# A change to a kernel

A Trainium2 kernel in Tile. Each change is traced through the code before it is run; then its result is given, and at the end why.

## The inputs

From the reference program:

~~~python
D_MODEL = 1024
BATCH = 1
SEQ = 1024
DEPTH = 1
DEC_BATCH = 8
DEC_SEQ = 4
PAST_LEN = 8192
PAGE_SIZE = 128
A_WIDTH = D_MODEL // 2
A_GROUPS = 4
A_GROUP_DIM = A_WIDTH // A_GROUPS
CHUNK = 128
B_HEADS = 8
HEAD_DIM = 64
B_WIDTH = B_HEADS * HEAD_DIM
KV_HEADS = 2
GQA = B_HEADS // KV_HEADS
BLOCK = 64
N_SELECT = 16
WINDOW = 512
CMP_HIDDEN = HEAD_DIM
N_KV_SLOTS = 6
N_PAGED_SLOTS = 4
QBLOCK = 128
D_FF = ((8 * D_MODEL // 3) + 127) // 128 * 128
CONV_W = 3
EPS = 1e-6
NEG = -1e30
FORCE_SCORE = 1e4
PAD_POS = -(2 ** 30)
KV_COLS = N_KV_SLOTS * KV_HEADS * HEAD_DIM
IN_COLS = 2 * A_WIDTH + B_WIDTH + KV_COLS + 3 * B_HEADS + 2 * D_MODEL
SPLIT_IDX = (2 * A_WIDTH, 2 * A_WIDTH + B_WIDTH, 2 * A_WIDTH + B_WIDTH + KV_COLS,
             2 * A_WIDTH + B_WIDTH + KV_COLS + 3 * B_HEADS)
kernel_name = "hybrid_gmlp_nsa_convffn_adaln_step"
~~~

The reference program's inputs, by name, type and shape:

~~~text
x_prompt: float32 [1, 1024, 1024]
x_sample: float32 [8, 4, 1024]
cache_kv: float32 [1, 640, 128, 4, 2, 64]
state_kv_win: float32 [1, 8, 512, 2, 2, 64]
state_ffn_conv: float32 [1, 8, 2, 5632]
page_table: int32 [8, 64]
c_prompt: float32 [1, 1024]
c_sample: float32 [8, 1024]
w_ada: float32 [1, 1024, 6144]
b_ada: float32 [1, 6144]
g_norm1: float32 [1, 1024]
w_in: float32 [1, 1024, 4376]
ln_v_g: float32 [1, 512]
ln_v_b: float32 [1, 512]
w_spatial: float32 [1, 4, 128, 128]
b_spatial: float32 [1, 4, 128]
cmp_pe: float32 [1, 2, 64, 64]
cmp_w1: float32 [1, 2, 64, 64, 64]
cmp_b1: float32 [1, 2, 64]
cmp_w2: float32 [1, 2, 64, 64]
cmp_b2: float32 [1, 2, 64]
w_branch_a: float32 [1, 512, 1024]
w_branch_b: float32 [1, 512, 1024]
w_out: float32 [1, 1024, 1024]
g_norm2: float32 [1, 1024]
w_up: float32 [1, 1024, 5632]
w_conv: float32 [1, 3, 5632]
b_conv: float32 [1, 5632]
w_down: float32 [1, 2816, 1024]
g_final: float32 [1024]
~~~

## The kernel

This version passes the check below. Parts that the changes do not touch are left out, as marked.

~~~python
from contextlib import ExitStack
import concourse.bass as bass
import concourse.tile as tile
from concourse import mybir
F32 = mybir.dt.float32
F32R = mybir.dt.float32r
BF = mybir.dt.bfloat16
I32 = mybir.dt.int32
AF = mybir.ActivationFunctionType
OP = mybir.AluOpType
AX = mybir.AxisListType
PSUM = bass.MemoryType.PSUM
R = 1056
NP = 1024
CH = ((0, 384), (384, 768), (768, 1056))
HR, HB = 528, 264
EPS = 1e-6
NEG = -1e30
AHEAD = 2
US = 2265
S2, S3 = 4, 2
EARLY = 8
TILES = (4, 5, 1, 6, 0, 7, 2, 3)
YP = (0, 1, 3, 5, 7), (2, 5)
VD = (0, 2, 4, 6, 8)
SCALE = {1: "dppd", 2: "ppddppdd"}
THIRD = (0, 1)
PAIRS = (0, 4, 1, 5, 2, 6, 3, 7) + tuple(range(8, 22))
class TP:
    count = 0
    def __init__(self, pool):
        self.pool = pool
    def __call__(self, shape, dt=F32, tag=None, bufs=None):
        TP.count += 1
        kw = {"name": f"t{TP.count}"}
        if tag is not None:
            kw["tag"] = tag
            kw["bufs"] = bufs
        return self.pool.tile(shape, dt, **kw)
    def release(self):
        self.pool.release()
def step_kernel(tc, A):
    nc = tc.nc
    sync, act, dve, pool, pe = nc.sync, nc.scalar, nc.vector, nc.gpsimd, nc.tensor
    spent = [0]
    def mm(out, lhsT, rhs, start, stop, skip=False):
        m, n = lhsT.shape[-1], rhs.shape[-1] if len(rhs.shape) == 2 else rhs.shape[-1] * rhs.shape[-2]
        spent[0] += n * m * 4 / 128 if lhsT.dtype == F32 else n
        return pe.matmul(out, lhsT, rhs, start=start, stop=stop, skip_group_check=skip)
    def turned_by(out, x):
        spent[0] += 240
        return pe.transpose(out, x, ident)
    def behind(ins):
        queue = ExitStack()
        for i in ins:
            queue.enter_context(tc.issue_after(i.ins))
        return queue
    def new_pool(name, side=None):
        kw = {} if side is None else {"side": side}
        return TP(tc.alloc_tile_pool(name=name, bufs=1, reuse_waits="tile", **kw))
    dram = TP(tc.alloc_tile_pool(name="dram", bufs=1, space=bass.MemoryType.DRAM))
    def psum_pool(n):
        return TP(tc.alloc_tile_pool(name=f"psum{n}", bufs=1, reuse_waits="tile", space=PSUM))
    psum = psum_pool(0)
    def pA():
        return psum([128, 512], F32, "A", 4)
    def pT():
        return psum([128, 512], F32, "T", 2)
    def pU():
        return psum([128, 512], F32, "U", 2)
    def pD():
        return psum([128, 2, 512], F32, "D", 2)
    def pM():
        return psum([128, 512], F32, "M", 4)
    C = new_pool("consts")
    C2 = new_pool("consts2", "right")
    S = new_pool("slots")
    NS = 24
    def slot(dt=F32):
        return S([128, R], dt, "S", NS)
# ... lines 81 to 111 left out
    def tmpi(shape, dt=F32):
        p, n = shape
        if room[0] % R + n > R:
            room[0] += -room[0] % R
        at = room[0]
        room[0] += n
        t = scratch[at // R][0:p, at % R:at % R + n]
        return t if dt == F32 else t.bitcast(dt)
    pi = tmpi([128, 1], I32)
    pool.iota(pi, pattern=[[0, 1]], base=0, channel_multiplier=1)
    ci = tmpi([128, 128], I32)
    pool.iota(ci, pattern=[[1, 128]], base=0, channel_multiplier=0)
    def part(shift, mask):
        a = tmpi([128, 1], I32)
        dve.tensor_scalar(a, pi, shift, mask, op0=OP.logical_shift_right, op1=OP.bitwise_and)
        f = tmpi([128, 1])
        dve.tensor_copy(f, a)
        return f
    def col(shift, mask, n=128):
        a = tmpi([128, n], I32)
        dve.tensor_scalar(a, ci[:, 0:n], shift, mask, op0=OP.logical_shift_right, op1=OP.bitwise_and)
        f = tmpi([128, n])
        dve.tensor_copy(f, a)
        return f
    p_t, p_b4, p_g, p_h = part(2, 3), part(5, 3), part(0, 3), part(4, 1)
    p_raw, p_q = part(0, 127), part(2, 31)
    c_q, c_j = col(2, 31), col(0, 3)
    grp = C2([128, 128])
    dve.tensor_scalar(grp, c_q, p_q, None, op0=OP.is_equal)
# ... lines 141 to 156 left out
    dve.tensor_scalar(old_win, old_win, -1.0, -NEG, op0=OP.add, op1=OP.mult)
    c_b4, c_t = col(5, 3), col(2, 3)
    c_bt = tmpi([128, 128])
    dve.tensor_scalar(c_bt, c_b4, 4.0, None, op0=OP.mult)
# ... lines 161 to 166 left out
    head01 = C2([128, 8])
    c_raw = col(0, 127)
    dve.tensor_scalar(head01, c_raw[:, 0:8], p_head, None, op0=OP.is_equal)
    tri32 = C2([128, 32])
# ... lines 171 to 174 left out
    W = new_pool("weights", "right")
    wq, RAWS = sync, 4
    R1 = new_pool("r1", "right")
    R0 = new_pool("r0")
    hblk = R1([32, 2, 64])
    pool.memset(hblk, 1.0)
    pool.affine_select(out=hblk, in_=hblk, pattern=[[-16, 2], [0, 64]], compare_op=OP.is_ge,
                       fill=0.0, base=0, channel_multiplier=1)
    pool.affine_select(out=hblk, in_=hblk, pattern=[[16, 2], [0, 64]], compare_op=OP.is_ge,
                       fill=0.0, base=15, channel_multiplier=-1)
    cT = R0([128, 8, 9])
    sync.dma_start(cT, A["cT"])
    X = R0([128, 8, R])
    xs = [X[:, k] for k in range(8)]
    def x_load(c):
        a, b = CH[c]
        for k in (0, 4):
            sync.dma_start(X[:, k:k + 4, a:b], A["xT"][k:k + 4, :, a:b].rearrange("k p r -> p k r"))
    x_load(0)
    bada = C2([128, 48])
# ... lines 195 to 198 left out
    dve.memset(sc, 0.0)
    th = R0([128, 8, 9])
    act.activation(th, cT, AF.Tanh, scale=0.5)
    dve.tensor_scalar(th, th, 0.5, 0.5, op0=OP.mult, op1=OP.add)
    dve.tensor_tensor(sc[:, :, 0:9], th, cT, op=OP.mult)
    mod = C([128, 48, 9])
    WP = 524
    def ada_load(ch, raw, per, queue):
        tiles = []
        for p0 in range(0, 8, per):
            t = raw()
            queue.dma_start(t, A["w_ada"][ch][:, p0 * 512:(p0 + per) * 512])
            tiles.append(t)
        return tiles
    def ada_chunk(ch, tiles, per, own, bank, bank2):
        ps = bank()
# ... lines 215 to 221 left out
        pt = bank2()
        v = pt[:, 0:64].rearrange("p (f c) -> p f c", c=16)
        for f in range(4):
            mm(v[:, f, 0:9], modev[:, f * 128:(f + 1) * 128], rep[:, 0:9], True, True)
        dve.tensor_tensor(mod[:, ch * 4:ch * 4 + 4], v[:, :, 0:9],
                          bada[:, ch * 4:ch * 4 + 4, None].to_broadcast([128, 4, 9]), op=OP.add)
    def mod_scale(which, norm, f=0, n=8):
        m = C([128, n, 9])
        dve.tensor_scalar(m, mod[:, which * 8 + f:which * 8 + f + n], 1.0, None, op0=OP.add)
        dve.tensor_tensor(m, m, g123[:, norm, f:f + n, None].to_broadcast([128, n, 9]), op=OP.mult)
        return m
    def row_sums(pv, ts):
        w = ts[0].shape[1]
        for i in range(-(-w // 128)):
            n = min(128, w - 128 * i)
            for k, t in enumerate(ts):
                m = mm(pv[0:n, i:i + 1], t[:, 128 * i:128 * i + n], ones, k == 0, k == len(ts) - 1)
        return m
    def rstd_rows(acc, a, b, pv=None):
# ... lines 241 to 255 left out
        for i in range(nt):
            n = min(128, w - 128 * i)
            m2 = pe.transpose(pr[:, 128 * i:128 * i + n], y[0:n, i:i + 1].to_broadcast([n, 128]), ident[0:n, 0:n])
        return pr[:, 0:w], m1, m2
    roots = []
    def newton_rsqrt(v, n):
        y = C([128, n], F32, f"rs_y{n}", 3)
        t = C([128, n], F32, f"rs_t{n}", 3)
        act.activation(t, v, AF.Sqrt)
        dve.reciprocal(y, t)
        dve.tensor_tensor(t, y, v, op=OP.mult)
        dve.scalar_tensor_tensor(t, t, -0.5, y, op0=OP.mult, op1=OP.mult)
        roots.append(dve.scalar_tensor_tensor(y, t, 1.5, y, op0=OP.add, op1=OP.mult))
        return y
    def modulate(t, f, scale, shift, a, b, eng=dve):
        e = min(b, NP) - a
        act.activation(t[:, 0:e], t[:, 0:e], AF.Identity, scale=scale[:, f, 0:1], bias=shift[:, f, 0:1])
        if b > NP:
            ts = t[:, e:b - a].rearrange("p (b t) -> p b t", t=4)
            eng.tensor_tensor(ts, ts, scale[:, f, 1:9, None].to_broadcast([128, 8, 4]), op=OP.mult)
            eng.tensor_tensor(ts, ts, shift[:, f, 1:9, None].to_broadcast([128, 8, 4]), op=OP.add)
    def split(t, hi, lo):
        act.copy(hi, t)
        dve.tensor_tensor(lo, t, hi.bitcast(F32), op=OP.subtract)
    RB = R0([128, R])
    def x_stats(c):
        a, b = CH[c]
        sq = [R0([128, 384], F32, "sq", 8)[:, 0:b - a] for k in range(8)]
        for k in range(8):
            act.activation(sq[k], xs[k][:, a:b], AF.Square)
            if k:
                dve.tensor_tensor(sq[0], sq[0], sq[k], op=OP.add)
        pv = pT()
        row_sums(pv, sq[0:1])
        act.copy(RB[:, a:b], rstd_rows(None, a, b, pv)[0])
    def x_mult(c):
        a, b = CH[c]
        for k in range(8):
            (pool if k % 3 == 2 else dve).tensor_tensor(xs[k][:, a:b], xs[k][:, a:b], RB[:, a:b], op=OP.mult)
    def wload(src, n):
        raw = W([128, WP], F32, "raw", RAWS)[:, 0:n]
        wq.dma_start(raw, src)
        hi = W([128, WP], F32R, "hi", 4)[:, 0:n]
        lo = W([128, WP], F32R, "lo", 4)[:, 0:n]
        split(raw, hi, lo)
        return hi, lo
    def rows_weights(ch):
        return [wload(A["w_rows"][ch][:, p0 * 262:(p0 + 2) * 262], 524) for p0 in range(0, 8, 2)]
    half = lambda: slot()[:, 0:1024]
    def ada_early(chunks):
        for ch in chunks:
            for _ in ada_chunk(ch, early[ch], 2, lambda: slot()[:, 0:512], pU, pT):
                pass
    early = {ch: ada_load(ch, half, 2, sync) for ch in (2, 3)}
    wr = rows_weights(2)
    for c in (1, 2):
        x_load(c)
    early |= {ch: ada_load(ch, half, 2, sync) for ch in (0, 1)}
    x_stats(0)
    x_mult(0)
    ada_early((2, 3))
    for c in (1, 2):
        x_stats(c)
        x_mult(c)
    ptab = C2([8, 64], I32)
    act.dma_start(ptab, A["pt"])
    dve.tensor_scalar(ptab, ptab, 0, 639, op0=OP.max, op1=OP.min)
    w1s = [slot() for _ in range(4)]
    for i in range(4):
        sync.dma_start(w1s[i][:, 0:1024], A["w1"][:, i * 8:(i + 1) * 8].rearrange("p d c -> p (d c)"))
    pec = R1([128, 32, 2])
    act.dma_start(pec, A["pe"])
    w2 = C2([128, 2, 64])
    dve.memset(w2, 0.0)
    for s in range(2):
        act.dma_start(w2[64 * s:64 * s + 64, s], A["w2"][64 * s:64 * s + 64])
    b1 = C2([128, 1])
    act.dma_start(b1, A["b1"])
    b2k = C2([128, 1])
    for h in range(2):
        act.dma_start(b2k[64 * h:64 * h + 64], A["b2"][0:64])
    b2v = C2([128, 2, 64])
    act.dma_start(b2v, bass.AP(tensor=A["b2"].tensor, offset=A["b2"].offset + 64, ap=[[0, 128], [0, 2], [1, 64]]))
    wq = act
    A1 = [mod_scale(1, 0, f, 4) for f in (0, 4)]
    B1 = mod[:, 0:8]
    hh = [slot(F32R) for _ in range(8)]
    hl = [slot(F32R) for _ in range(8)]
    def scaled_tile(k, a, b):
        t, hi = xs[k][:, a:b], hh[k][:, a:b]
        col = A1[k // 4][:, k % 4, 0:1]
        act.activation(hi, t, AF.Copy, scale=col)
        dve.scalar_tensor_tensor(hl[k][:, a:b], t, col, hi.bitcast(F32), op0=OP.mult, op1=OP.subtract)
    def h_tile(k, a, b):
        t = xs[k][:, a:b]
        e = min(b, NP) - a
        if k % 3 == 1:
            act.activation(t[:, 0:e], t[:, 0:e], AF.Identity, scale=A1[k // 4][:, k % 4, 0:1], bias=B1[:, k, 0:1])
        else:
            dve.tensor_scalar(t[:, 0:e], t[:, 0:e], A1[k // 4][:, k % 4, 0:1], B1[:, k, 0:1], op0=OP.mult, op1=OP.add)
        if b > NP:
            ts = t[:, e:b - a].rearrange("p (b t) -> p b t", t=4)
            dve.tensor_tensor(ts, ts, A1[k // 4][:, k % 4, 1:9, None].to_broadcast([128, 8, 4]), op=OP.mult)
            dve.tensor_tensor(ts, ts, B1[:, k, 1:9, None].to_broadcast([128, 8, 4]), op=OP.add)
        hi = act.copy(hh[k][:, a:b], t)
        return hi, (pool if k % 3 == 2 else dve).tensor_tensor(hl[k][:, a:b], t, hh[k][:, a:b].bitcast(F32),
                                                                 op=OP.subtract)
    def weights_t(src, K):
        hi, lo = [], []
        for p0 in range(0, K, 4):
            n = min(4, K - p0)
            a, b = wload(src[:, p0 * 128:(p0 + n) * 128], n * 128)
            for i in range(n):
                hi.append(a[:, i * 128:(i + 1) * 128])
                lo.append(b[:, i * 128:(i + 1) * 128])
        return hi, lo
    def products(w, xh, xl, a, b, evac, behind=(), bank=pA):
        ps = bank()[:, 0:b - a]
        K = len(xh)
        for k in reversed(range(K)):
            with ExitStack() as queue:
                for step, ins in behind:
                    if K - 1 - k >= step:
                        queue.enter_context(tc.issue_after(ins.ins))
                mm(ps, w[0][k], xh[k][:, a:b], k == K - 1, False)
                mm(ps, w[0][k], xl[k][:, a:b], False, False)
                mm(ps, w[1][k], xh[k][:, a:b], False, k == 0)
        evac(a, b, ps)
    def dense(src, K, xh, xl, evac, load_weights=weights_t):
        w = load_weights(src, K)
        for a, b in CH:
            products(w, xh, xl, a, b, evac)
    def after(t):
        dve.tensor_copy(t[0:1, 0:1], G[0:1, 6, 12:13])
        return t
    G = C2([128, 9, 24])
    vs_new = C2([128, 256])
    dve.memset(vs_new, 0.0)
    def rows(ch, steps=[(tt, k) for tt in range(9) for k in range(8)]):
        hi, lo = [], []
        for a, b in wr:
            for i in range(2):
                hi.append(a[:, i * 262:(i + 1) * 262])
                lo.append(b[:, i * 262:(i + 1) * 262])
        banks = {}
        for tt, k in steps:
            n = 128 if tt < 8 else 32
            c0 = tt * 128
            x0 = min(c0, R - 128)
            if k == 0:
                banks[tt] = pA()[:, 0:262]
            ps = banks[tt]
            mm(ps, hh[k][:, x0:x0 + 128], hi[k], k == 0, False)
            mm(ps, hh[k][:, x0:x0 + 128], lo[k], False, False)
            mm(ps, hl[k][:, x0:x0 + 128], hi[k], False, k == 7)
            if k < 7:
                continue
            ps = ps[c0 - x0:128]
            if ch != 2 or tt == 8:
                dve.tensor_copy(G[0:n, tt, 6 * ch:6 * ch + 6], ps[:, 256:262])
            if ch < 2:
                if ch == 0 and tt in VD:
                    dve.tensor_copy(vn[tt][:, ch * 256:(ch + 1) * 256], ps[:, 0:256])
                else:
                    act.copy(vn[tt][:, ch * 256:(ch + 1) * 256], ps[:, 0:256])
                if ch == 1:
                    act.activation(vn[tt], vn[tt], AF.Gelu_apprx_tanh)
                continue
            if ch == 2 and tt < 8:
                unshifted.append(R0([128, 384], F32, "sq", 8)[:, 0:262])
                act.copy(unshifted[-1], ps)
                continue
            rk = R1([128, 256], F32, "rk", 3)[0:n]
            act.copy(rk, ps[:, 0:256])
            pool.dma_start(A["o_rows"][ch - 2][c0:c0 + n], rk)
            if ch == 3 and tt == 8:
                dve.tensor_copy(vs_new[0:32], rk)
    unshifted = []
    def shift_rows():
        bh, bl = R1([128, 8], F32R), R1([128, 8], F32R)
        split(B1[:, :, 0], bh, bl)
        ps = pA()[:, 0:262]
        for k in range(8):
            a, b = wr[k // 2]
            c = 262 * (k % 2)
            hi, lo = (t[:, k:k + 1].to_broadcast([128, 128]) for t in (bh, bl))
            mm(ps, hi, a[:, c:c + 262], k == 0, False)
            mm(ps, hi, b[:, c:c + 262], False, False)
            mm(ps, lo, a[:, c:c + 262], False, k == 7)
        for tt, rk in enumerate(unshifted):
            dve.tensor_tensor(rk, rk, ps, op=OP.add)
            dve.tensor_copy(G[:, tt, 12:18], rk[:, 256:262])
            pool.dma_start(A["o_rows"][0][128 * tt:128 * tt + 128], rk[:, 0:256])
            v = rk[:, 0:256].rearrange("p (s h e d) -> p s h e d", s=2, h=2, e=2)
            for be in range(2):
                for dh in range(2):
                    (dve if dh else pool).tensor_copy(
                        xb[64 * dh:64 * dh + 64, :, :, 2 * tt + be, :].rearrange("p d s h -> p s h d"),
                        v[64 * be:64 * be + 64, :, :, dh, :])
    LATE = 9
    KC, VC = slot(), slot()
    kc_of = lambda b: KC[:, b * 128:(b + 1) * 128]
    vc_of = lambda b: VC[:, b * 128:(b + 1) * 128]
    def w1(d, s):
        return w1s[d // 8][:, (d % 8) * 128 + 64 * s:(d % 8) * 128 + 64 * s + 64]
    b1t = C2([128, 1])
    pages, starts, freed = ([], [], []), [], {}
    def load_pages(items, after=None, share=(1, 4, 6), depth=2):
        for n in range(0, len(items), 4):
            i = items[n][2]
            own = 2 if share == "pool" and n == 12 else int(len(starts) % 8 in share) if share != "pool" else 0
            queue, kind = ((sync, mybir.EngineType.SP), (act, mybir.EngineType.Activation),
                           (pool, mybir.EngineType.Pool))[own]
            before = pages[own]
            def load():
                return nc.values_load_multi_w_load_instructions(
                    ptab[i // 64:i // 64 + 1, i % 64:i % 64 + 4], engines=[kind],
                    min_val=0, max_val=639, skip_runtime_bounds_check_because="the table was clamped on chip")[1]
            with ExitStack() as order:
                if len(before) >= depth:
                    order.enter_context(tc.issue_after(before[-depth].ins))
# ... lines 477 to 479 left out
            for (dst, src, _), r in zip(items[n:n + 4], rs):
                d = queue.dma_start(dst, src[bass.ds(r, 1)].rearrange("g p c -> p (g c)"))
            before.append(d)
            starts.append(d)
    hidden = []
    paged = {}
    def compress_load(n):
        b, half = n // 2, n % 2
        home = "b" if n >= LATE and n % 2 else "a"
        st = (R2B if home == "b" else PG)([128, 32, 256], F32, "st", 1)
        load_pages([(st[:, i], A["pcmp"], b * 64 + half * 32 + i) for i in range(32)], freed.get(home),
                   () if n == 5 else (1, 4, 6))
        paged[n] = st, home
    def compress(n):
        if n not in paged:
            compress_load(n)
        st, home = paged.pop(n)
        ps = pU()
        for d in range(32):
            for s in range(2):
                m = mm(ps[64 * s:64 * s + 64, 0:128], w1(d, s),
                       st[:, :, s * 128 + 4 * d:s * 128 + 4 * d + 4], d == 0, d == 31)
            if d == 0 and hidden:
                compress_end(m)
        return n, ps, home
    def compress_act(n, ps, home):
        g = small(128, "pa", 3).rearrange("p (h c) -> p h c", h=2) if n == 15 else PG([128, 2, 64], F32, "g", 1)
        freed[home] = act.activation(g.rearrange("p h n -> p n h"), ps[:, 0:128].rearrange("p (n h) -> p n h", h=2),
                                     AF.Gelu_apprx_tanh, bias=b1t)
        hidden.append((n, g))
    def compress_end(m=None, bank=None):
        n, g = hidden.pop()
        b, half = n // 2, n % 2
        q0 = 64 * half
        pt = (bank or (pT if n >= 14 else pU))()
        with behind([m] if m else []):
            for h in range(2):
                mm(pt[64 * h:64 * h + 64, 0:64], w2[:, 0], g[:, h], True, True)
            for h in range(2):
                mm(pt[q0:q0 + 64, 64 + 64 * h:128 + 64 * h], g[:, h], w2[:, 1], True, True)
        with tc.high_priority() if n >= 14 else ExitStack():
            dve.tensor_scalar(kc_of(b)[:, 64 * half:64 * half + 64], pt[:, 0:64], b2k, None, op0=OP.add)
            dve.tensor_tensor(vc_of(b)[q0:q0 + 64], pt[q0:q0 + 64, 64:192],
                              b2v[q0:q0 + 64].rearrange("p h d -> p (h d)"), op=OP.add)
    last = []
    xc = R1([128, 32, 2, 33])
    xb = xc[:, :, :, 0:32].rearrange("p d s (n h) -> p d s n h", h=2)
    pool.tensor_copy(xc[:, :, :, 32], pec)
    for c in range(3):
        for k in range(8):
            scaled_tile(k, CH[c][0], min(CH[c][1], NP))
        rows(2, [(tt, k) for h in (range(4), range(4, 8)) for tt in range(3 * c, min(3 * c + 3, 8)) for k in h])
    ada_early((0, 1))
    for c in (2, 0, 1):
        with behind(last):
            for k in range(8):
                last = h_tile(k, *CH[c])
        if c == 2:
            shift_rows()
            rows(2, [(8, k) for k in range(8)])
    R0.release()
    PG = new_pool("pages")
    with behind(last):
        wr = rows_weights(3)
    rows(3)
    wr = rows_weights(0)
    first = compress(0)
    kcb = C2([128, 2, 16])
    dve.memset(kcb, 0.0)
    vcb = C2([128, 4, 128])
    dve.memset(vcb, 0.0)
    ps = pU()
    for d in range(32):
        for s in range(2):
            mm(ps[64 * s:64 * s + 64, 0:33], w1(d, s), xc[:, d, s], d == 0, d == 31)
    dve.tensor_tensor(b1t, ps[:, 32:33], b1, op=OP.add)
    gp = R1([128, 32])
    act.activation(gp.rearrange("p (h n) -> p n h", h=2), ps[:, 0:32].rearrange("p (n h) -> p n h", h=2),
                   AF.Gelu_apprx_tanh, bias=b1t)
    pt = pT()
    for h in range(2):
        mm(pt[64 * h:64 * h + 64, 0:16], w2[0:64, 0], gp[0:64, 16 * h:16 * h + 16], True, True)
    for h in range(2):
        dve.tensor_scalar(kcb[64 * h:64 * h + 64, h], pt[64 * h:64 * h + 64, 0:16],
                          b2k[64 * h:64 * h + 64], None, op0=OP.add)
    pt = pT()
    mm(pt[0:32, 0:64], gp[64:128], w2[64:128, 1], True, True)
    vt = R1([32, 64])
    dve.tensor_tensor(vt, pt[0:32, 0:64], b2v[0:32, 0], op=OP.add)
    for j in range(4):
        dve.tensor_tensor(vcb[32 * j:32 * j + 32, j].rearrange("p (h d) -> p h d", h=2),
                          vt[:, None, :].to_broadcast([32, 2, 64]), hblk, op=OP.mult)
    compress_act(*first)
    R1.release()
    RV = new_pool("rv", "right")
    RV2 = new_pool("rv2", "right")
    vn = [RV([128, 512]) for _ in range(8)] + [RV([32, 512])]
    lng = after(RV2([128, 512], F32, "sg", 2))
    lnb = after(RV2([128, 512], F32, "sg", 2))
    sync.dma_start(lng, bass.AP(tensor=A["ln"].tensor, offset=A["ln"].offset, ap=[[0, 128], [1, 512]]))
    sync.dma_start(lnb, bass.AP(tensor=A["ln"].tensor, offset=A["ln"].offset + 512, ap=[[0, 128], [1, 512]]))
    wspf = after(RV2([128, 512]))
    wsp = wspf.rearrange("p (g t) -> p g t", g=4)
    sync.dma_start(wsp, A["wspT"])
    pool.affine_select(out=wsp, in_=wsp, pattern=[[0, 4], [1, 128]], compare_op=OP.is_ge,
                       fill=0.0, base=0, channel_multiplier=-1)
    bspf = after(RV2([128, 512]))
    bsp = bspf.rearrange("p (g t) -> p g t", g=4)
    sync.dma_start(bsp, bass.AP(tensor=A["b_sp"].tensor, offset=A["b_sp"].offset,
                                ap=[[0, 128], [128, 4], [1, 128]]))
    wsp4 = RV2([32, 4, 4])
    for b in range(8):
        sync.dma_start(wsp4[4 * b:4 * b + 4], A["wspT"][0:4, :, 0:4])
    wsps = RV2([32, 4, 8, 4])
    for g in range(4):
        dve.tensor_tensor(wsps[:, g], wsp4[:, g, None, :].to_broadcast([32, 8, 4]),
                          tri32[0:32].rearrange("p (b t) -> p b t", t=4), op=OP.mult)
    rows(0)
    wr = rows_weights(1)
    compress_act(*compress(1))
    rows(1)
    compress_act(*compress(2))
    mv = RV2([128, 9, 2])
    dve.memset(mv, 1.0)
    for tt in range(9):
        n = 128 if tt < 8 else 32
        st = RV2([128, 6], F32, "bn", 2)[0:n]
        dve.bn_stats(st, vn[tt])
        dve.bn_aggr(mv[0:n, tt], st)
    vv = C2([128, 9])
    dve.tensor_scalar(vv, mv[:, :, 1], EPS, None, op0=OP.add)
    y = newton_rsqrt(vv, 9)
    for tt in range(9):
        n = 128 if tt < 8 else 32
        dve.tensor_scalar(vn[tt], vn[tt], mv[0:n, tt, 0:1], y[0:n, tt:tt + 1],
                          op0=OP.subtract, op1=OP.mult)
        dve.tensor_tensor(vn[tt], vn[tt], lng[0:n], op=OP.mult)
        dve.tensor_tensor(vn[tt], vn[tt], lnb[0:n], op=OP.add)
    sync.dma_start(A["o_vch"], vn[8])
    act.activation(G[:, 0:8], G[:, 0:8], AF.Tanh, scale=0.5)
    act.activation(G[0:32, 8], G[0:32, 8], AF.Tanh, scale=0.5)
    dve.tensor_scalar(G[:, 0:8], G[:, 0:8], 0.5, 0.5, op0=OP.mult, op1=OP.add)
    dve.tensor_scalar(G[0:32, 8], G[0:32, 8], 0.5, 0.5, op0=OP.mult, op1=OP.add)
    sig_d = dram([16, 128, R])
    stored = []
    def merge_gate(j, sg):
        dense(A["w_t"][10 + j], 8, hh, hl,
              lambda a, b, ps, sg=sg: act.activation(sg[:, a:b], ps, AF.Tanh, scale=0.5))
        dve.tensor_scalar(sg, sg, 0.5, 0.5, op0=OP.mult, op1=OP.add)
        stored.append(pool.dma_start(sig_d[j], sg))
        return sg
    ya_d = dram([4, 128, R])
    for j in range(4):
        u = slot()
        dense(A["w_t"][j], 8, hh, hl,
              lambda a, b, ps, u=u: act.activation(u[:, a:b], ps, AF.Gelu_apprx_tanh))
        for s in range(3):
# ... lines 637 to 651 left out
            pool.tensor_tensor(uc, uc, tmp[:, 0:w], op=OP.mult)
        sync.dma_start(ya_d[j], u)
        if j % 2:
            compress_act(*compress(3 + j // 2))
# ... lines 656 to 658 left out
    QB = C2([128, 8, 2, 4, 4])
    dve.memset(QB, 0.0)
    k_new = C2([128, 2, 32])
    def query(j):
        q = slot()
        dense(A["w_t"][4 + j], 8, hh, hl,
              lambda a, b, ps, t=q: act.mul(t[:, a:b], ps, 0.125))
        for h in range(2):
            dve.tensor_copy(QB[64 * h:64 * h + 64, :, h, :, j],
                            q[64 * h:64 * h + 64, NP:R].rearrange("p (b t) -> p b t", t=4))
        pool.dma_start(q_d[j], q)
    kr_of = []
    def key(j):
        kr = slot()
        kr_of.append(kr)
        dense(A["w_t"][8 + j], 8, hh, hl, lambda a, b, ps, t=kr: act.copy(t[:, a:b], ps))
        dve.tensor_copy(k_new[:, j], kr[:, NP:R])
        pool.dma_start(A["o_k"][j], kr)
        if j == 1:
            for b in range(8):
                pool.dma_start(A["o_wsk"][b][:, 508:512], kr[:, NP + 4 * b:NP + 4 * b + 4])
    GR = C2([128, 2, 3])
    GS = C2([128, 8])
    MB = C2([128, 8, 32])
    YCW = C2([128, 2, 128])
    def small(w, tag, bufs):
        return C2([128, w], F32, tag, bufs)
    def blocks(gr, bank):
        pt = bank()
# ... lines 688 to 694 left out
        ps = bank()
# ... lines 696 to 698 left out
        nm = small(1, "ps", 3)
        dve.tensor_reduce(nm, ps[:, 0:128], axis=AX.X, op=OP.max, negate=True)
        p = small(128, "pa", 3)
        su = small(1, "ps", 3)
        act.activation(p, ps[:, 0:128], AF.Exp, bias=nm, accum_out=su)
        r = small(1, "ps", 3)
        dve.tensor_scalar(r, su, 1e-30, None, op0=OP.max)
        dve.reciprocal(r, r)
        dve.tensor_scalar(p, p, r, None, op0=OP.mult)
        yield US * 6
        pt = bank()
        mm(pt[:, 0:4], rep, g4, True, True)
        dve.tensor_copy(GS[:, 4 * gr:4 * gr + 4], pt[:, 0:4])
        pt = bank()
        mm(pt[:, 0:128], grp, p, True, True)
        MA = small(128, "pa", 3)
# ... lines 715 to 717 left out
        m8 = small(8, "m8", 2)
        dve.max(m8, wk)
        dve.match_replace(wk, m8, wk, -1.0)
        m8 = small(8, "m8", 2)
        dve.max(m8, wk)
        dve.memset(m8[:, 5:8], -5.0)
        dve.match_replace(wk, m8, wk, -1.0)
        dve.tensor_scalar(wk, wk, 0.0, NEG, op0=OP.is_ge, op1=OP.mult)
        pt = bank()
        pe.transpose(pt[:, 0:128], p, ident)
        pct = small(128, "pa", 3)
        act.copy(pct, pt[:, 0:128])
        yield US * 8
        pt = bank()
# ... lines 732 to 742 left out
        pt = bank()
# ... lines 744 to 765 left out
    KX = new_pool("kx", "right")
    R3 = new_pool("r3", "right")
    KH, KL = [], []
    def key_tiles(j):
        k0, k1 = slot(F32R), slot(F32R)
        l0, l1 = slot(F32R), KX([128, NP], F32R) if j else slot(F32R)
        f = kr_of[j][:, 0:NP]
        for h, k, l in ((0, k0, l0), (1, k1, l1)):
            own, other = slice(64 * h, 64 * h + 64), slice(64 - 64 * h, 128 - 64 * h)
            act.copy(k[own, 0:NP], f[own])
            act.copy(k[other, 0:NP], f[own])
            dve.tensor_tensor(l[own, 0:NP], f[own], k[own, 0:NP].bitcast(F32), op=OP.subtract)
            dve.tensor_copy(l[other, 0:NP], l[own, 0:NP].bitcast(F32))
        KH.append((k0, k1))
        KL.append((l0, l1))
    def queries(i, l):
        c0 = 128 * i
        qs = slot(F32R)
        dve.tensor_copy(qs[0:1, 0:1], l[0:1, 0:1].bitcast(F32))
        for j in range(4):
            q = qt[j][:, c0:c0 + 128]
            for h in range(2):
                own, other = slice(64 * h, 64 * h + 64), slice(64 - 64 * h, 128 - 64 * h)
                c = (4 * h + j) * 128
                act.copy(qs[own, c:c + 128], q[own])
                dve.tensor_tensor(qs[other, c:c + 128], q[own], qs[own, c:c + 128].bitcast(F32), op=OP.subtract)
        return qs
    key_tiles(0)
# ... lines 794 to 797 left out
    VV = [slot(), slot()]
# ... lines 799 to 810 left out
    def page_buffer():
        n = len(uses)
        uses.append(None)
        assert n < 4 or uses[n - 4] is not None
        return n, R3S([128, 4, 4, 256], F32, f"st{n % 4}", 1), uses[n - 4] if n >= 4 else None
    YS = R3([128, 8, 32])
    near = {}
    def near_scores(gr):
        use, st, _ = page_buffer()
# ... lines 820 to 825 left out
        ps = pM()
# ... lines 827 to 829 left out
        pt = pM()
# ... lines 831 to 843 left out
    def near_turn(gr):
        use, wv, s = near[gr]
        pst = R3([128, 640], F32, "pst", 2)
        pt = pM()
        for k in range(4):
            turned_by(pt[:, 128 * k:128 * k + 128], s[:, 128 * k:128 * k + 128])
        act.copy(pst[:, 0:512], pt)
        pt = pM()
        turned_by(pt[0:32, 0:128], s[:, 512:544])
        pool.memset(pst[:, 512:640], 0.0)
        dve.tensor_copy(pst[0:32, 512:640], pt[0:32, 0:128])
        near[gr] = use, wv, pst
# ... lines 856 to 866 left out
        pt = pM()
# ... lines 868 to 876 left out
        use, st, after = page_buffer()
# ... lines 878 to 887 left out
        ps = pM()
# ... lines 889 to 895 left out
    def sel_turn(n, s):
        pst = R3([128, 640], F32, "pst", 2)
        pt = pM()
        for k in range(4):
            turned_by(pt[:, 128 * k:128 * k + 128], s[:, 128 * k:128 * k + 128])
        dve.tensor_copy(pst[:, 0:512], pt)
        if n % 4 == 0:
            pt = pM()
            turned_by(pt[0:32, 0:128], s[:, 512:544])
            pool.memset(pst[:, 512:544], 0.0)
            dve.tensor_copy(pst[0:32, 512:544], pt[0:32, 0:32])
        return pst
    def sel_values(n, use, st, pst):
        b, u = n // 4, n % 4
        po = pM()
        for k in range(4):
            for c in range(4):
                mm(po[32 * c:32 * c + 32, 0:128], pst[:, 128 * k + 32 * c:128 * k + 32 * c + 32],
                   st[:, c, k, 128:256], k == 0, k == 3 and not (u == 0 and c == 0))
        if u == 0:
            mm(po[0:32, 0:128], pst[:, 512:544], vs_new[:, 0:128], False, True)
        o = R3([128, 128], F32, "ou", 7)
        uses[use] = act.copy(o, po[:, 0:128])
        sel_state[b][2].append(o)
# ... lines 920 to 926 left out
        pt = pM()
# ... lines 928 to 931 left out
        act.activation(f, nm4, AF.Exp, scale=-1.0, bias=nM)
# ... lines 933 to 937 left out
        pt = pM()
# ... lines 939 to 947 left out
        pt = pM()
# ... lines 949 to 951 left out
    def ada_late():
        ch = next(ada_next)
        use, st, _ = page_buffer()
        st = st.rearrange("p a b c -> p (a b c)")
        for p0 in (0, 2048):
            sync.dma_start(st[:, p0:p0 + 2048], A["w_ada"][ch][:, p0:p0 + 2048])
        part = ada_chunk(ch, [st], 8, lambda: R3([128, 544], F32, "su", 2)[:, 0:512], pM, pM)
        uses[use] = next(part)
        return part
    def v_of(kt, branch, h):
        c0 = (kt % 4) * 256 + branch * 128 + 64 * h
        return VV[kt // 4][:, c0:c0 + 64]
# ... lines 964 to 968 left out
        ps = pM()
# ... lines 970 to 987 left out
        pt = pM()
# ... lines 989 to 994 left out
    def span_of(i, branch):
        first = max(0, i - 4) if branch else 0
        return first, i + 1 - first
    def scores(n, branch, heads):
# ... lines 999 to 1002 left out
        ps = pD()
        L = 128 * nk
# ... lines 1005 to 1018 left out
        P = slot()
# ... lines 1020 to 1031 left out
    def attend(n):
        if n >= len(units):
            return []
        i, _ = units[n]
        state[n] = R3([128, 2, 2], F32, "m4", 4), R3([128, 2, 2], F32, "s4a", 4), {}
        return [lambda b=b, hs=hs: scores(n, b, hs) for b in range(2) for hs in (((0,), (1,)) if i >= 4 else ((0, 1),))]
# ... lines 1038 to 1040 left out
        i, _ = units[n]
        probs = state[n][2]
        def group(parts):
            pt = pM()
            c = 0
            for branch, h, k, w in parts:
                for b in range(k, k + w):
                    turned_by(pt[:, c:c + 128], probs[branch, h][:, 128 * b:128 * b + 128])
                    c += 128
            c = 0
            for branch, h, k, w in parts:
                (act.copy if w > 2 else dve.tensor_copy)(probs[branch, h][:, 128 * k:128 * (k + w)], pt[:, c:c + 128 * w])
                c += 128 * w
# ... lines 1054 to 1069 left out
    def norm(n):
        i, j = units[n]
        s4 = state[n][1]
        dve.reciprocal(s4, s4)
        dve.tensor_tensor(s4, s4, G[:, i, 8:24].rearrange("p (b h g) -> p b h g", b=2, h=2)[:, :, :, j], op=OP.mult)
        f = R3([128, 256], F32, "f4", 1)
        pool.tensor_copy(f.rearrange("p (b h d) -> p b h d", b=2, h=2), s4[:, :, :, None].to_broadcast([128, 2, 2, 64]))
        state[n] += f,
    def values(n):
        i, j = units[n]
        _, _, probs, f = state.pop(n)
# ... lines 1081 to 1097 left out
    def later(steps, wait):
        pending.append([spent[0] + wait, steps])
    def advance(p):
        wait = next(p[1], None)
        if wait is None:
            pending.remove(p)
        else:
            p[0] = spent[0] + wait
    def one_more():
        for p in list(pending):
            if p[0] <= spent[0]:
                advance(p)
    def deal():
        nonlocal m
        one_more()
        if begin is not None and m < 33 and spent[0] >= max(begin + m * every, turned_at[0] + US * 1.2 if m else 0):
            m += 1
            sel_step(m - 1)
    def hurry():
        advance(min(pending, key=lambda p: p[0]))
    held, turned, turned_at = {}, {}, [0]
# ... lines 1119 to 1129 left out
            def turning():
                turned[m] = sel_turn(m, held[m][2])
                turned_at[0] = spent[0]
                yield from ()
            later(turning(), US * 3)
    UNIT, SEL = 1504, 6400
# ... lines 1136 to 1138 left out
    def ya_load():
        for i in (0, 2):
            use, st, _ = page_buffer()
            st = st.rearrange("p a b c -> p (a b c)")[:, 0:2 * R].rearrange("p (j r) -> p j r", r=R)
            sync.dma_start(st, ya_d[i:i + 2].rearrange("j p r -> p j r"))
            ya.extend([st[:, 0], st[:, 1]])
            uses[use] = ()
        use, st, _ = page_buffer()
        st = st.rearrange("p a b c -> p (a b c)").rearrange("p (m c) -> p m c", c=512)
        sync.dma_start(st, A["w_ba"].rearrange("m p c -> p m c"))
        return st
    def ya_split(j):
        a, l = slot(F32R), slot(F32R)
        split(ya[j], a, l)
        ah.append(a)
        al.append(l)
    def near_turning(gr):
        near_turn(gr)
        yield from ()
# ... lines 1158 to 1204 left out
        def ending():
            compress_end(None, pM)
            yield from ()
# ... lines 1208 to 1248 left out
    W = new_pool("weights3", "right")
    def raw_load(src, late=lambda t: t):
        t = late(W([128, 512], F32, "raw", 6))[:, 0:src.shape[1]]
        sync.dma_start(t, src)
        return t
    def weights(src, K, late=lambda t: t):
        w = [], []
        for k in range(0, K, 4):
            hi, lo = parts(raw_load(src[:, 128 * k:128 * min(k + 4, K)], late))
            w[0].extend(hi)
            w[1].extend(lo)
        return w
    def parts(x):
        n = x.shape[1]
        hi, lo = (W([128, 512], F32R, tag, 4)[:, 0:n] for tag in ("hi", "lo"))
        split(x, hi, lo)
        return [[t[:, c:c + 128] for c in range(0, n, 128)] for t in (hi, lo)]
# ... lines 1266 to 1279 left out
        def evac(a, b, ps, t=t, m=m):
            ins = dve.tensor_tensor(t[:, a:b], t[:, a:b], ps, op=OP.mult)
            pool.tensor_tensor(t[:, a:b], ma[m][:, a:b], t[:, a:b], op=OP.add)
            late.append(lambda: split(t[:, a:b], mh[m][:, a:b], ml[m][:, a:b]))
            if len(late) > 1:
                with tc.issue_after(ins.ins):
                    late.pop(0)()
# ... lines 1287 to 1289 left out
    def residual(x, f, gate, a, b, ps, base):
        e = min(b, NP)
        dve.scalar_tensor_tensor(x[:, a:e], ps[:, 0:e - a], gate[:, f, 0:1], base[:, a:e], op0=OP.mult, op1=OP.add)
        if b > NP:
            t = C([128, 8, 4], F32, "rt", 2)
            dve.tensor_tensor(t, ps[:, NP - a:R - a].rearrange("p (b t) -> p b t", t=4),
                              gate[:, f, 1:9, None].to_broadcast([128, 8, 4]), op=OP.mult)
            dve.tensor_tensor(x[:, NP:R].rearrange("p (b t) -> p b t", t=4),
                              base[:, NP:R].rearrange("p (b t) -> p b t", t=4), t, op=OP.add)
    def squares(acc, x, a, b, eng=dve):
        if acc is None:
            acc = N2([128, 384], F32, "acc", 2)[:, 0:b - a]
            act.activation(acc, x, AF.Square)
            return acc
        sq = N2([128, 384], F32, "sq", 2)[:, 0:b - a]
        act.activation(sq, x, AF.Square)
        eng.tensor_tensor(acc, acc, sq, op=OP.add)
        return acc
# ... lines 1308 to 1315 left out
    BS = [slot(F32R) for _ in range(8)]
    def h2_tile(k, rb, a, b, eng=dve):
        t = hr[k][:, a:b]
        dve.tensor_tensor(t, x1[k][:, a:b], rb, op=OP.mult)
        modulate(t, k, A2, B2, a, b, eng)
        e = min(b, HR)
        if e > a:
            split(hr[k][:, a:e], BS[k][:, a:e], BS[k][:, HR + a:HR + e])
# ... lines 1324 to 1343 left out
    RU = 1074
# ... lines 1345 to 1348 left out
    copied = []
    def half_products(w, x, banks, behind=(), start=True):
        steps = list(behind)
        for c in range(2):
# ... lines 1353 to 1362 left out
    def up_tile():
        up = R5B([128, RU], F32, "up", 3)
        pool.memset(up[:, 0:2], 0.0)
        return up
    def sample_of(t):
        return t[:, 1026:RU].rearrange("p (b t) -> p b t", t=6)[:, :, 2:6]
    def pieces(up, half):
        if half == 0:
            return [(up[:, 2 + HB * c:2 + HB * c + HB], c, 0, HB) for c in range(2)]
        return [(up[:, 2 + HR:2 + HR + HB], 0, 0, HB), (up[:, 2 + HR + HB:2 + NP], 1, 0, NP - HR - HB),
                (sample_of(up), 1, NP - HR - HB, 32)]
    def by4(t, n):
        return t.rearrange("p (b t) -> p b t", t=4) if n == 32 else t
    def conv(n, up):
        us = up[:, 1026:RU].rearrange("p (b t) -> p b t", t=6)
        copied.append(pool.tensor_copy(cout[:, n, 0:2], up[:, 1024:1026]))
        pool.tensor_copy(cout[:, n, 2:18].rearrange("p (b t) -> p b t", t=2), us[:, :, 4:6])
        acc = R5B([128, RU], F32, "acc", 2)
        w = RU - 2
        act.activation(acc[:, 0:w], up[:, 0:w], AF.Identity, scale=cw[:, n, 0:1], bias=cw[:, n, 3:4])
        dve.scalar_tensor_tensor(acc[:, 0:w], up[:, 1:1 + w], cw[:, n, 1:2], acc[:, 0:w], op0=OP.mult, op1=OP.add)
        dve.scalar_tensor_tensor(acc[:, 0:w], up[:, 2:2 + w], cw[:, n, 2:3], acc[:, 0:w], op0=OP.mult, op1=OP.add)
        return acc
    def first_products(j, behind=()):
        t = slot()
        X = [pA(), pA()]
        for i in range(2):
            half_products([w[4 * i:4 * i + 4] for w in early[j]], BS[4 * i:4 * i + 4], X,
                          behind[1:] if i else behind[0:1], not i)
            for c in range(2):
                act.copy(t[:, HR * i + HB * c:HR * i + HB * c + HB], X[c][:, 0:HB])
        return t
# ... lines 1395 to 1401 left out
        def add_up():
            eng = pool if j else dve
            eng.tensor_tensor(s1, a21, a22, op=OP.add)
            eng.tensor_tensor(s2, s1, a11, op=OP.subtract)
            eng.tensor_tensor(s3, a11, a21, op=OP.subtract)
            eng.tensor_tensor(s4, a12, s2, op=OP.subtract)
# ... lines 1408 to 1410 left out
    def pair(j, cst, raws, sums, add_up, begun=None):
# ... lines 1412 to 1416 left out
        def product(w, x, X, start=True):
            half_products(parts(w), x, X, (), start)
        def add(up, half, banks, other):
            for o, c, c0, n in pieces(up, half):
                dve.tensor_tensor(o, by4(banks[c][:, c0:c0 + n], n), other(c, c0, n), op=OP.add)
        def part_of(t, off):
            return lambda c, c0, n: by4(t[:, off + HB * c + c0:off + HB * c + c0 + n], n)
        def half_of(up):
            return lambda c, c0, n: sample_of(up) if n == 32 else up[:, 2 + HR + HB * c + c0:2 + HR + HB * c + c0 + n]
        S, Z = [pT(), pT()], [pU(), pU()]
        if begun is None:
            X = [pA(), pA()]
# ... lines 1429 to 1446 left out
        else:
# ... lines 1448 to 1455 left out
            else:
                S, Z = Z, S
# ... lines 1458 to 1461 left out
            if j == 0:
                Z = [pT(), pT()]
                product(s1, T1, Z)
            add(ug, 1, Z, u3)
            X = [pA(), pA()]
# ... lines 1467 to 1479 left out
    def windows(n):
        with tc.issue_after(copied[-1].ins):
            pool.dma_start(A["o_wsk"][n][:, 0:508], A["wk"][n][:, 4:512])
            pool.dma_start(A["o_wsv"][n][0:508], A["wv"][n][4:512])
    b1 = lambda k: hr[k][:, 0:HR]
    b2 = lambda k: hr[k][:, HR:R]
    T4, B22, F = [], [], []
    def turned(x, t):
        act.copy(t[:, 0:HR], x)
        dve.tensor_tensor(t[:, HR:R], x, t[:, 0:HR].bitcast(F32), op=OP.subtract)
        return t
    def sums_of(k):
        h2_tile(k, *done)
        h2_tile(4 + k, *done)
        f = slot()
        F.append((f[:, 0:HR], f[:, HR:R]))
        dve.tensor_tensor(F[k][0], b2(4 + k), b2(k), op=OP.subtract)
        dve.tensor_tensor(F[k][1], F[k][0], b1(k), op=OP.add)
        turned(F[k][1], T2[k])
# ... lines 1499 to 1514 left out
        dve.tensor_tensor(b2(k), b2(k), b1(k), op=OP.subtract)
# ... lines 1516 to 1522 left out
        end = pair(j, *(pair_weights(j) if j else loaded[0]), begun[j] if j < len(begun) else None)
# ... lines 1524 to 1526 left out
    def late(t):
        if not ff[0]:
            dve.tensor_copy(t[0:1, 0:1], end.bitcast(F32)[0:1, 0:1])
        return t
    done = None
    ff = [[], [], []]
    def ff_pair(c):
        (a, b), k0 = CH[c], len(ff[c])
        w = b - a
        for k in (k0, k0 + 1):
            home = (0 if k < 6 else 1, 2 if k < 6 else 0 if k < 16 else 1, 0 if k < 6 else 1 if k < 16 else 2)[c]
            t = R6([128, 768], F32R, "ff", 16) if home == 1 else R6B([128, 768], F32R, "ff", 6) if home else slot(F32R)
            hi, lo = t[:, 0:w], t[:, 384:384 + w]
            sync.dma_start(lo.bitcast(F32), ff_d[k][:, a:b])
            split(lo.bitcast(F32), hi, lo)
            ff[c].append((hi, lo))
    def down_weights(m, k0, n):
        wd[m].extend(zip(*weights(A["w_down"][m][:, 128 * k0:128 * (k0 + n)], n, late)))
    def down(m, f, ps, k0, k1, behind=()):
        for k in range(k0, k1):
            with ExitStack() as queue:
                for step, ins in behind:
                    if k >= step:
                        queue.enter_context(tc.issue_after(ins.ins))
                mm(ps, wd[m][k][0], f[k][0], k == 0, False)
                mm(ps, wd[m][k][0], f[k][1], False, False)
                mm(ps, wd[m][k][1], f[k][0], False, k == 21)
    def y_tile(m, rb, a, b, row=None):
        if m in YP[a == CH[2][0]]:
            pool.tensor_tensor(x1[m][:, a:b], x1[m][:, a:b], rb, op=OP.mult)
        else:
            dve.scalar_tensor_tensor(x1[m][:, a:b], x1[m][:, a:b], g123[:, 2, m:m + 1], rb if row is None else row, op0=OP.mult, op1=OP.mult)
        (act if m % 2 and a == CH[2][0] else sync).dma_start(A["o_y"][m][:, a:b], x1[m][:, a:b])
# ... lines 1560 to 1633 left out
def layouts(np, i):
# ... lines 1635 to 1645 left out
    def stat(a):
        K, M = a.shape
        return a.reshape(K // 128, 128, M // 128, 128).transpose(2, 1, 0, 3).reshape(M // 128, 128, K)
    f["w_t"] = stat(wt)
    rows = []
# ... lines 1651 to 1679 left out
_OUTS = {
# ... lines 1681 to 1683 left out
def kernel(**inputs):
# ... lines 1685 to 1690 left out
    for k, a in arrays.items():
        args[k] = nc.dram_tensor(k, a.shape, mybir.dt.from_np(a.dtype), kind="ExternalInput").ap()
    for k, s in _OUTS.items():
        args[k] = nc.dram_tensor(k, s, F32, kind="ExternalOutput").ap()
# ... lines 1695 to 1698 left out
    rows, kt = r["o_rows"], r["o_k"]
# ... lines 1700 to 1710 left out
~~~

## The check

Each version is built for the chip and then run in the instruction-level simulator with its race detector on. The run must end, and the outputs must be finite and agree with the reference within bounds. A version can fail by a data race, a semaphore race, a deadlock, NaN or inf, wrong values, a read of memory that it has not written, or a refusal by the build. The simulator fills memory that was never written with NaN and refuses most reads of bytes that still belong to an earlier tile. Tile gives a tile its slot at its first write; tiles of one tag take their slots in the order in which the code first writes them, while other ready work may be reordered; a deadlock over slots is found when the kernel is built.

## Change 1, to the kernel above

~~~diff
--- before.py
+++ after.py
@@ -280,7 +280,7 @@
     RB = R0([128, R])
     def x_stats(c):
         a, b = CH[c]
-        sq = [R0([128, 384], F32, "sq", 8)[:, 0:b - a] for k in range(8)]
+        sq = [R0([128, 384], F32, "sq", 4)[:, 0:b - a] for k in range(8)]
         for k in range(8):
             act.activation(sq[k], xs[k][:, a:b], AF.Square)
             if k:
@@ -314,29 +314,6 @@
     x_stats(0)
     x_mult(0)
     ada_early((2, 3))
-    for c in (1, 2):
-        x_stats(c)
-        x_mult(c)
-    ptab = C2([8, 64], I32)
-    act.dma_start(ptab, A["pt"])
-    dve.tensor_scalar(ptab, ptab, 0, 639, op0=OP.max, op1=OP.min)
-    w1s = [slot() for _ in range(4)]
-    for i in range(4):
-        sync.dma_start(w1s[i][:, 0:1024], A["w1"][:, i * 8:(i + 1) * 8].rearrange("p d c -> p (d c)"))
-    pec = R1([128, 32, 2])
-    act.dma_start(pec, A["pe"])
-    w2 = C2([128, 2, 64])
-    dve.memset(w2, 0.0)
-    for s in range(2):
-        act.dma_start(w2[64 * s:64 * s + 64, s], A["w2"][64 * s:64 * s + 64])
-    b1 = C2([128, 1])
-    act.dma_start(b1, A["b1"])
-    b2k = C2([128, 1])
-    for h in range(2):
-        act.dma_start(b2k[64 * h:64 * h + 64], A["b2"][0:64])
-    b2v = C2([128, 2, 64])
-    act.dma_start(b2v, bass.AP(tensor=A["b2"].tensor, offset=A["b2"].offset + 64, ap=[[0, 128], [0, 2], [1, 64]]))
-    wq = act
     A1 = [mod_scale(1, 0, f, 4) for f in (0, 4)]
     B1 = mod[:, 0:8]
     hh = [slot(F32R) for _ in range(8)]
@@ -344,8 +321,8 @@
     def scaled_tile(k, a, b):
         t, hi = xs[k][:, a:b], hh[k][:, a:b]
         col = A1[k // 4][:, k % 4, 0:1]
-        act.activation(hi, t, AF.Copy, scale=col)
-        dve.scalar_tensor_tensor(hl[k][:, a:b], t, col, hi.bitcast(F32), op0=OP.mult, op1=OP.subtract)
+        m = act.activation(hi, t, AF.Copy, scale=col)
+        return m, dve.scalar_tensor_tensor(hl[k][:, a:b], t, col, hi.bitcast(F32), op0=OP.mult, op1=OP.subtract)
     def h_tile(k, a, b):
         t = xs[k][:, a:b]
         e = min(b, NP) - a
@@ -407,7 +384,7 @@
             ps = banks[tt]
             mm(ps, hh[k][:, x0:x0 + 128], hi[k], k == 0, False)
             mm(ps, hh[k][:, x0:x0 + 128], lo[k], False, False)
-            mm(ps, hl[k][:, x0:x0 + 128], hi[k], False, k == 7)
+            end = mm(ps, hl[k][:, x0:x0 + 128], hi[k], False, k == 7)
             if k < 7:
                 continue
             ps = ps[c0 - x0:128]
@@ -422,7 +399,7 @@
                     act.activation(vn[tt], vn[tt], AF.Gelu_apprx_tanh)
                 continue
             if ch == 2 and tt < 8:
-                unshifted.append(R0([128, 384], F32, "sq", 8)[:, 0:262])
+                unshifted.append(R0([128, 262], F32, "un", 8))
                 act.copy(unshifted[-1], ps)
                 continue
             rk = R1([128, 256], F32, "rk", 3)[0:n]
@@ -430,6 +407,7 @@
             pool.dma_start(A["o_rows"][ch - 2][c0:c0 + n], rk)
             if ch == 3 and tt == 8:
                 dve.tensor_copy(vs_new[0:32], rk)
+        return end
     unshifted = []
     def shift_rows():
         bh, bl = R1([128, 8], F32R), R1([128, 8], F32R)
@@ -521,15 +499,42 @@
             dve.tensor_scalar(kc_of(b)[:, 64 * half:64 * half + 64], pt[:, 0:64], b2k, None, op0=OP.add)
             dve.tensor_tensor(vc_of(b)[q0:q0 + 64], pt[q0:q0 + 64, 64:192],
                               b2v[q0:q0 + 64].rearrange("p h d -> p (h d)"), op=OP.add)
+    ptab = C2([8, 64], I32)
+    act.dma_start(ptab, A["pt"])
+    dve.tensor_scalar(ptab, ptab, 0, 639, op0=OP.max, op1=OP.min)
+    pec = R1([128, 32, 2])
+    act.dma_start(pec, A["pe"])
+    w2 = C2([128, 2, 64])
+    dve.memset(w2, 0.0)
+    for s in range(2):
+        act.dma_start(w2[64 * s:64 * s + 64, s], A["w2"][64 * s:64 * s + 64])
+    b1 = C2([128, 1])
+    act.dma_start(b1, A["b1"])
+    b2k = C2([128, 1])
+    for h in range(2):
+        act.dma_start(b2k[64 * h:64 * h + 64], A["b2"][0:64])
+    b2v = C2([128, 2, 64])
+    act.dma_start(b2v, bass.AP(tensor=A["b2"].tensor, offset=A["b2"].offset + 64, ap=[[0, 128], [0, 2], [1, 64]]))
+    wq = act
     last = []
     xc = R1([128, 32, 2, 33])
     xb = xc[:, :, :, 0:32].rearrange("p d s (n h) -> p d s n h", h=2)
     pool.tensor_copy(xc[:, :, :, 32], pec)
     for c in range(3):
+        if c:
+            with behind(last):
+                x_stats(c)
+                x_mult(c)
         for k in range(8):
-            scaled_tile(k, CH[c][0], min(CH[c][1], NP))
-        rows(2, [(tt, k) for h in (range(4), range(4, 8)) for tt in range(3 * c, min(3 * c + 3, 8)) for k in h])
-    ada_early((0, 1))
+            last = scaled_tile(k, CH[c][0], min(CH[c][1], NP))
+        end = rows(2, [(tt, k) for h in (range(4), range(4, 8)) for tt in range(3 * c, min(3 * c + 3, 8)) for k in h])
+        if c:
+            with behind([end]):
+                ada_early((c - 1,))
+    w1s = [slot() for _ in range(4)]
+    for i in range(4):
+        dve.tensor_copy(w1s[i][0:1, 0:1], mod[0:1, 7, 0:1])
+        sync.dma_start(w1s[i][:, 0:1024], A["w1"][:, i * 8:(i + 1) * 8].rearrange("p d c -> p (d c)"))
     for c in (2, 0, 1):
         with behind(last):
             for k in range(8):
~~~

### Trace

1. Hunks in order.
- Tag "sq" in R0 goes from 8 to 4 slots.
- Removed from the early position: x_stats and x_mult for c = 1, 2, the loads of ptab, w1s, pec, w2, b1, b2k, b2v, and `wq = act`.
- scaled_tile returns its two instructions.
- rows names its last matmul `end`.
- `unshifted` tiles move to a new tag "un", [128, 262], 8 slots.
- rows returns `end`.
- The small loads return before `xc`. x_stats(c) and x_mult(c) enter the c loop behind `last`. ada_early((c - 1,)) follows rows behind `end`. w1s (tag "S", 24 slots) moves after the loop, each tile with a one-element copy from `mod[0:1, 7, 0:1]` ahead of its DMA.

2. Do four "sq" slots deadlock? sq[0] is the accumulator and lives until `row_sums(pv, sq[0:1])`. sq[1], sq[2], sq[3] fill the other three. sq[4] needs sq[1] gone, whose only reader is `dve.tensor_tensor(sq[0], sq[0], sq[k], op=OP.add)` at k = 1, which needs nothing later. sq[7] waits likewise on the add at k = 4. At the next c, all earlier tiles have been consumed. `unshifted` has left this tag, so no long-lived tile sits in it. No cycle here.

3. Tag "un": tt = 0..2 at c = 0, 3..5 at c = 1, 6..7 at c = 2, eight tiles in eight slots, all read in shift_rows. At tt = 8 the condition `ch == 2 and tt < 8` is false. Each tile is written whole by `act.copy(unshifted[-1], ps)`, with `c0 - x0` = 0, so 128 partitions by 262.

4. Space in R0 per partition: before, 8 × 1536 = 12288 bytes. After, 4 × 1536 = 6144 plus 8 × 1048 = 8384 (8448 if each slot pads to 1056), at most 14592. Growth is about 2.3 KB. The total cannot be formed, since pool contents in lines 81 to 111 are left out. The small C2 and R1 tiles keep their sizes.

5. Tag "S", the order of first writes. Before the change: early[2], early[3] (4 tiles each, `range(0, 8, 2)`), early[0], early[1] (8 more), the `own` tiles of chunks 2 and 3, w1s (4), hh and hl (16), then the `own` tiles of chunks 0 and 1. With early[2], early[3] gone, the live count was 8 + 4 + 16 = 28, above NS = 24.

6. That count disagrees with a passing kernel and needs resolving. `ada_load(ch, half, 2, sync)` loads `per * 512` = 1024 columns a tile, eight k in four tiles, so four per chunk stands. hh[k] and hl[k] are first written in scaled_tile at c = 0, k = 0..7. In the old order 8 + 4 held leaves 12, so hh[6] would need early[0] released. The readers of early[0] sit in ada_chunk, which needs an `own` tile, perhaps of the same tag and later in order. Lines 215 to 221 decide whether `own()` is called when per = 2, and when. The printed `modev` is made there. Also `scratch` in lines 81 to 111 may hold slots early. These lines are left out; the old count cannot be closed from the printed code. One reading fits: the scheduler runs the early[0] matmuls ahead, since "other ready work may be reordered", releases those four tiles before any `own` write, and hh[6] onward take them. The evacuation into `own` follows hl[7].

7. The new order under the same count. early[0] and early[1] hold 8 slots. hh and hl need 16 at c = 0. The sum is 24, exactly NS, provided early[2], early[3] and their `own` tiles are released, which ada_early((2, 3)) does without any later work, and provided scratch is released after the constants. KC and VC get slots only at compress_end, far later.

8. Now ada_early((0,)) at c = 1 runs under `behind([end])`, so its PE instructions queue after the last matmul of rows for tt = 3..5. Can that matmul run? It needs hh, hl in columns 384..768, already holding slots, x_stats(1), x_mult(1) and pA banks (three of four per call). None needs an S slot. Then the chunk 0 matmuls read early[0], resident, into a pU bank, and release four slots. The `own` tile, an evacuation target read as `modev` by the matmuls into `pt`, takes one of them. This holds if `own` is first written after the matmuls; a write ahead of them would find 24 of 24 taken, but the same write would also have blocked at 28 in the passing order, harder still. The new order asks less of the tag than the old one. Chunk 1 at c = 2 has slack of four.

9. w1s: first written by `dve.tensor_copy(w1s[i][0:1, 0:1], mod[0:1, 7, 0:1])`. mod[:, 4:8] is written by ada_chunk for ch = 1 (`mod[:, ch * 4:ch * 4 + 4]`), traced at c = 2, just above. So index 7 is written before the read. By then the early tiles are gone, live count 16 + 4 = 20. Both operands are fp32 in SBUF at partition 0, legal for VectorE. The DMA overwrites the element; Tile tracks that write-after-write. The first reader is `compress(0)`, after R0.release().

10. Stats order. scaled_tile at c reads xs columns CH[c][0]..min(CH[c][1], 1024), now after x_mult(c) in the same trip. c = 0 uses the early x_mult(0). At c = 2, x_mult covers 768..1056 before h_tile reads it. rows for tt = 6, 7 reads columns 768..1024, written by scaled_tile(k, 768, 1024). Each chunk is multiplied by RB once. A1 uses mod 8..15, chunks 2 and 3, done early. B1 is mod 0..7, read first in h_tile and shift_rows, after both late chunks.

11. The `behind(last)` edges. At c = 1, ACT and DVE instructions of x_stats follow scaled_tile(7) of c = 0, both traced earlier; no backward edge arises. In the second loop `last` now starts as scaled_tile's pair at c = 2 instead of an empty list; both are instructions with `.ins`, like h_tile's pair. h_tile overwrites hh and hl after rows has read them, ordered by Tile. PSUM: x_stats uses pT and whatever rstd_rows takes (left out); rows has evacuated its banks independently, and ada's pU bank is drained without waiting on stats.

12. Moved names. ptab, w2, b2k, b2v are used in closures called later; pec is loaded just before `pool.tensor_copy(xc[:, :, :, 32], pec)`. `wq = act` is set before the next wload, `rows_weights(3)`. Every rows call has steps, so `end` is bound.

13. Weighing. No certain fault was found. The possible ones are a deadlock on tag "S" at 24 of 24 when chunk 0 is held behind `end`, and a space refusal from 2.3 KB more in R0. The riskiest new access is the `own` slot of chunk 0, closed by the release of early[0] after its matmuls, with w1s moved after the loop. The forecast is a pass.

Verdict before the run: it passes the check (chance of passing: 66 in 100).

### Result

The version passed the check. It also gave the right result on a Trainium2 chip.

## Why change 1 passed

A near version deadlocked:

~~~text
DeadlockException: Deadlock detected!
Tile t83_381 (needed by I-439, InstActivation from kernel.py::324) is waiting for a slot of tag 'S' of pool 'slots' (bufs=24); all of that tag's slots are held by t100_401, t101_402, t102_403, t48_269, t49_271, t50_273, t51_275, t52_277, t53_279, t54_281, t55_283, t77_375, t78_376, t79_377, t80_378, t81_379, t82_380, t85_383, t86_384, t87_385, t88_386, t89_387, t90_388, t99_400.
If the tiles on a line above must be live at the same time, raise bufs= for their tag or give some of them another tag.
  line 1700, in kernel: with tile.TileContext(nc, schedule_with_timeline_sim=True) as tc:
~~~

From that version to this one:

~~~diff
--- before.py
+++ after.py
@@ -503,8 +503,4 @@
     act.dma_start(ptab, A["pt"])
     dve.tensor_scalar(ptab, ptab, 0, 639, op0=OP.max, op1=OP.min)
-    w1s = [slot() for _ in range(4)]
-    for i in range(4):
-        dve.tensor_copy(w1s[i][0:1, 0:1], mod[0:1, 7, 0:1])
-        sync.dma_start(w1s[i][:, 0:1024], A["w1"][:, i * 8:(i + 1) * 8].rearrange("p d c -> p (d c)"))
     pec = R1([128, 32, 2])
     act.dma_start(pec, A["pe"])
@@ -536,4 +532,8 @@
             with behind([end]):
                 ada_early((c - 1,))
+    w1s = [slot() for _ in range(4)]
+    for i in range(4):
+        dve.tensor_copy(w1s[i][0:1, 0:1], mod[0:1, 7, 0:1])
+        sync.dma_start(w1s[i][:, 0:1024], A["w1"][:, i * 8:(i + 1) * 8].rearrange("p d c -> p (d c)"))
     for c in (2, 0, 1):
         with behind(last):
~~~

The tightest place is tag "S", 24 slots. At c = 0 the eight tiles of early[0] and early[1] and the sixteen of `hh` and `hl` fill it exactly. The early tiles are freed only by `ada_early((c - 1,))`, which the change holds under `behind([end])`, so it needs all sixteen written first. The deciding rule comes from the check: a tile gets its slot at its first write, and tiles of one tag are first written in code order. No other tile of that tag may therefore still hold a slot when the last of `hh` and `hl` are first written.

What keeps it right is that `w1s` is first written after the c loop. Its first write reads `mod[0:1, 7, 0:1]`, produced by chunk 1, when the early tiles have been consumed: 16 + 4 = 20.

The near version writes `w1s` before the loop: 8 + 4 = 12 held, 12 left, six hh/hl pairs. The message fits: eight early tiles (t48_269 to t55_283), four `w1s` (t99_400 to t102_403), and twelve others, hh[0..5] (t77 to t82) and hl[0..5] (t85 to t90). The waiting tile t83_381 is hh[6]: line 324 is `m = act.activation(hi, t, AF.Copy, scale=col)` in scaled_tile. The tile counter confirms the names: after hh (t77 to t84) and hl (t85 to t92) come `G`, `vs_new`, `KC`, `VC`, `b1t` and `ptab` (t93 to t98), then `w1s`. The kernel before the change also had `w1s` early, but its `ada_early((0, 1))` stood behind no `end`, so the early matmuls could likely run ahead and free slots.

The trace in hindsight. Two sentences are false. Step 5 calls 28 the live count of the old order, but that kernel passed with 24 slots, so 28 tiles were never live together. Step 8 says the new order asks less of the tag than the old one, but the new order needs all 24 slots at once, and the old order, having passed, needed no more than 24. Steps 7 to 9 decided it: 8 + 16 = 24 with `w1s` moved after the loop. Step 5's count of 28 against 24 is what the near version's message shows, 8 + 4 + 12 held. Steps 6 and 8 rested on the left-out body of ada_chunk; step 6's account of the old order is a guess, not run. Step 7 assumed `scratch` is released, step 11 left rstd_rows open, step 4 could not total the space. The pass settles three doubts for the build: the `own` tile of chunk 0 gets a slot, `scratch` does not block the sixteen, and the growth of at most 2304 bytes a partition in R0 fits.

To carry over. When a change holds the reader of some tiles behind later work, count the tiles of that tag first written before that work and still holding a slot against its slots. Include tiles that are loaded early and read late.
